# A change to a kernel

A Trainium2 kernel in Tile. Each change is traced through the code before it is run; then its result is given, and at the end why.

## The inputs

From the reference program:

~~~python
D_MODEL = 1024
BATCH = 1
SEQ = 256
DEPTH = 2
CHUNK = 64
Q_BLOCK = 128
ATT_HEADS = 8
ATT_HEAD_DIM = 64
ATT_WIDTH = ATT_HEADS * ATT_HEAD_DIM
IDX_HEADS = 8
IDX_DIM = 32
TOPK_MAX = 256
TOPK_FRACTION = 4
SSM_WIDTH = D_MODEL // 4
SSM_GROUP = 16
SSM_GROUPS = SSM_WIDTH // SSM_GROUP
SSM_STATE = 64
DT_MIN = 1e-3
DT_MAX = 1e-1
CONV_WIDTH = D_MODEL // 4
CONV_KSIZE = 31
MIX_WIDTH = ATT_WIDTH + SSM_WIDTH + CONV_WIDTH
D_FF = 2816
N_MOD = 9
NORM_EPS = 1e-6
IN_COLS = (ATT_WIDTH, ATT_HEAD_DIM, ATT_HEAD_DIM, IDX_HEADS * IDX_DIM, IDX_DIM, IDX_HEADS, SSM_WIDTH, 2 * CONV_WIDTH)
IN_WIDTH = sum(IN_COLS)
IN_SPLITS = tuple(int(s) for s in np.cumsum(IN_COLS)[:-1])
kernel_name = 'chunk_causal_hybrid_dsa_s5_conformer'
_first_inputs = setup_inputs
_narrow_inputs = setup_inputs
~~~

The reference program's inputs, by name, type and shape:

~~~text
x: float32 [1, 256, 1024]
c: float32 [1, 1024]
mod_w: float32 [2, 1024, 9216]
mod_b: float32 [2, 9216]
ffn1_norm: float32 [2, 1024]
ffn1_w_gu: float32 [2, 1024, 5632]
ffn1_w_down: float32 [2, 2816, 1024]
mix_norm: float32 [2, 1024]
w_in: float32 [2, 1024, 1704]
w_out: float32 [2, 1024, 1024]
att_out_norm: float32 [2, 512]
ssm_out_norm: float32 [2, 256]
conv_out_norm: float32 [2, 256]
ssm_a_re: float32 [2, 16, 64]
ssm_a_im: float32 [2, 16, 64]
ssm_log_dt: float32 [2, 16]
ssm_b_re: float32 [2, 16, 64, 16]
ssm_b_im: float32 [2, 16, 64, 16]
ssm_c_re: float32 [2, 16, 16, 64]
ssm_c_im: float32 [2, 16, 16, 64]
ssm_d: float32 [2, 16, 16]
ssm_w_glu: float32 [2, 256, 512]
conv_w_dw: float32 [2, 31, 256]
conv_b_dw: float32 [2, 256]
conv_ln_g: float32 [2, 256]
conv_ln_b: float32 [2, 256]
conv_w_pw: float32 [2, 256, 256]
ffn2_norm: float32 [2, 1024]
ffn2_w_gu: float32 [2, 1024, 5632]
ffn2_w_down: float32 [2, 2816, 1024]
final_norm: float32 [1024]
~~~

## The kernel

This version passes the check below. Parts that the changes do not touch are left out, as marked.

~~~python
import math
from contextlib import ExitStack
import concourse.bass as bass
import concourse.tile as tile
from concourse import mybir
from concourse._compat import with_exitstack
from concourse.masks import make_identity
F32 = mybir.dt.float32
F32R = mybir.dt.float32r
BF16 = mybir.dt.bfloat16
I32 = mybir.dt.int32
AF = mybir.ActivationFunctionType
ALU = mybir.AluOpType
PSUM = bass.MemoryType.PSUM
P = 128
D = 1024
KD = D // P
EPS = 1e-6
UN = 1024
RB = 4
HB = 5
SPILLED = (6, 7)
HOOK0 = {0: 2, 1: 1, 2: 1, 3: 1, 4: 1, 8: 1, 9: 9}
HOOK1 = {1: 1, 6: 1, 7: 9}
# ... lines 25 to 29 left out
G = 16
GC = 16
NCH = 32
TC = 8
TAPS = 31
class Stream:
    def __init__(self, nc, raw_p, hl_p):
        self.nc, self.raw_p, self.hl_p = nc, raw_p, hl_p
        self.units = []
        self.loaded = self.prepped = self.got = 0
        self.used = self.wprep = 0
        self.ready = []
    def load_upto(self, n):
        while self.loaded < min(n, len(self.units)):
            u = self.units[self.loaded]
            u["raw"] = self.raw_p.tile([P, UN], F32, tag="raw", name="raw")
            u["load"](u["raw"])
            self.loaded += 1
    def prep_one(self):
        nc = self.nc
        self.load_upto(self.prepped + RB)
        u = self.units[self.prepped]
        raw = u["raw"]
        if u["kind"] == "w":
            n = u["n"]
            hi = self.hl_p.tile([P, UN], F32R, tag="hi", name="hi")
            lo = self.hl_p.tile([P, UN], F32R, tag="lo", name="lo")
            nc.scalar.activation(hi[:, :n], raw[:, :n], AF.Copy)
            nc.vector.tensor_sub(lo[:, :n], raw[:, :n], hi[:, :n].bitcast(F32))
            self.ready.append((hi, lo))
            self.wprep += 1
        else:
            u["use"](raw)
        self.prepped += 1
        self.load_upto(self.prepped + RB)
    def ahead(self):
        while self.prepped < len(self.units) and (
            self.units[self.prepped]["kind"] != "w" or self.wprep < self.used + HB - 1
        ):
            self.prep_one()
    def get(self):
        while len(self.ready) <= self.got:
            self.prep_one()
        r = self.ready[self.got]
        self.got += 1
        return r
    def done(self, n=1):
        self.used += n
        self.ahead()
@with_exitstack
def kernel_body(
    ctx: ExitStack,
    tc: tile.TileContext,
    x, c, mod_w, mod_b, ffn1_norm, ffn1_w_gu, ffn1_w_down, mix_norm, w_in, w_out,
    att_out_norm, ssm_out_norm, conv_out_norm, ssm_a_re, ssm_a_im, ssm_log_dt,
    ssm_b_re, ssm_b_im, ssm_c_re, ssm_c_im, ssm_d, ssm_w_glu, conv_w_dw, conv_b_dw,
    conv_ln_g, conv_ln_b, conv_w_pw, ffn2_norm, ffn2_w_gu, ffn2_w_down, final_norm,
    out,
):
    nc = tc.nc
    L = mod_w.shape[0]
    FF = ffn1_w_down.shape[1]
    NJ = FF // 256
    const = ctx.enter_context(tc.tile_pool(name="const", bufs=1))
    raw_p = ctx.enter_context(tc.tile_pool(name="raw", bufs=RB))
    hl_p = ctx.enter_context(tc.tile_pool(name="hl", bufs=HB))
    row_p = ctx.enter_context(tc.tile_pool(name="row", bufs=1))
    one_p = ctx.enter_context(tc.tile_pool(name="one", bufs=1))
    two_p = ctx.enter_context(tc.tile_pool(name="two", bufs=2))
    sm_p = ctx.enter_context(tc.tile_pool(name="sm", bufs=4))
# ... lines 100 to 109 stand in the diff
        return pool.tile([P, 512], F32, tag="b", name=nm)
    zid = const.tile([P, 240], F32, name="zid")
    nc.gpsimd.memset(zid, 0.0)
    ident = zid[:, :P]
    make_identity(nc, ident, nomemset=True)
# ... lines 115 to 118 left out
    dmask = const.tile([P, G], F32, name="dmask")
# ... lines 120 to 122 left out
    for i in range(1):
        bias_t.append(const.tile([P, 512], F32, name=f"bias{i}"))
        nc.gpsimd.memset(bias_t[i], 0.0)
    xt = []
    c_rows = s1([KD, P], F32, "c_rows")
    nc.sync.dma_start(c_rows, c.rearrange("o (k p) -> (o k) p", p=P))
    for t in range(2):
        xt.append(const.tile([P, D], F32, name=f"x{t}"))
# ... lines 131 to 137 left out
        ps = bank(ps_m, "ps_c")
# ... lines 139 to 143 left out
        for nm, v in (("b_dw", conv_b_dw), ("ln_g", conv_ln_g), ("ln_b", conv_ln_b)):
# ... lines 145 to 150 left out
        ps = bank(ps_m, "ps_ca")
# ... lines 152 to 154 left out
    def rsqrt_col(v):
# ... lines 156 to 158 left out
        nc.vector.tensor_scalar(y.bitcast(I32), v.bitcast(I32), -0.5, magic, op0=ALU.mult, op1=ALU.add)
        for _ in range(2):
# ... lines 161 to 163 left out
            nc.vector.scalar_tensor_tensor(a, y, v, y, op0=ALU.mult, op1=ALU.mult)
            nc.vector.scalar_tensor_tensor(b, a, -10.0 / 3.0 * s * s, a, op0=ALU.add, op1=ALU.mult)
            nc.vector.scalar_tensor_tensor(y2, b, 5.0 * s ** 4, y, op0=ALU.add, op1=ALU.mult)
            y = y2
            s = 8.0 / 3.0 * s ** 5
        return y
    def rms_col(parts, n, scale=1.0):
# ... lines 171 to 177 stand in the diff
            nc.vector.tensor_scalar(ms, ss[:, 0:1], ss[:, 1:2], EPS, op0=ALU.add, op1=ALU.add)
        else:
            nc.vector.tensor_scalar_add(ms, ss[:, 0:1], EPS)
        return rsqrt_col(ms)
    def split_T(ps, hi, lo):
        nc.scalar.activation(hi, ps, AF.Copy)
        nc.vector.tensor_sub(lo, ps, hi.bitcast(F32))
    xTh, xTl = {}, {}
    def new_xT(t):
        xTh[t] = one_p.tile([P, KD, P], F32R, tag=f"xTh{t}", name=f"xTh{t}")
        xTl[t] = one_p.tile([P, KD, P], F32R, tag=f"xTl{t}", name=f"xTl{t}")
    def adaln(t, a_row, b_row):
        xas = [s2([P, 512], "xa") for _ in range(2)]
        new_xT(t)
        rstd = rms_col([xt[t][:, :512], xt[t][:, 512:]], D)
        for h in range(2):
            cs = slice(512 * h, 512 * h + 512)
            nc.vector.tensor_mul(xas[h], xt[t][:, cs], a_row[:, cs])
        for h in range(2):
            cs = slice(512 * h, 512 * h + 512)
# ... lines 198 to 203 left out
    def mm3(ps, xh, xl, wh, wl, start, stop):
        nc.tensor.matmul(ps, xh, wh, start=start, stop=False)
        nc.tensor.matmul(ps, xh, wl, start=False, stop=False)
        nc.tensor.matmul(ps, xl, wh, start=False, stop=stop)
    def residual(t, ps, g_row):
        for h in range(2):
            cs = slice(512 * h, 512 * h + 512)
            y = s2([P, 512], "ytmp")
            nc.vector.tensor_mul(y, ps[h], g_row[:, cs])
            nc.vector.tensor_add(xt[t][:, cs], xt[t][:, cs], y)
    st = Stream(nc, raw_p, hl_p)
    rows = {}
    finished = []
    norms = [(ffn1_norm, 1), (mix_norm, 4), (ffn2_norm, 7)]
    def mod_units(l, m):
        res = []
        for half in range(2):
            s = {}
            c0 = m * D + 512 * half
            def use_fn(q, s=s, half=half, c0=c0):
                def use(raw):
                    if q == 0:
# ... lines 226 to 231 left out
                        if half == 0 and m not in SPILLED:
                            rows[(l, m)] = row_p.tile([P, D], F32, tag=("b", "a", "g")[m % 3], name=f"row{l}_{m}")
# ... lines 234 to 248 left out
                def load(raw):
                    nc.sync.dma_start(
                        raw.rearrange("p (k n) -> p k n", k=2),
                        mod_w[l, 256 * q:256 * q + 256, c0:c0 + 512].rearrange("(k p) n -> p k n", p=P))
# ... lines 253 to 256 left out
    def mod_flush():
        while finished:
            l, m, half, acc = finished.pop(0)
            kind = m % 3
            ps = bank(ps_m, "ps_mod")
            nc.tensor.matmul(ps, ones, acc, start=True, stop=True)
            if m in SPILLED:
                if half == 0:
                    spill[(l, m)] = tc.dram_tile([1, D], F32, name=f"spill{l}_{m}")
                r = s2([1, 512], "sprow")
                nc.scalar.activation(r, ps[0:1, :], AF.Copy)
                nc.scalar.dma_start(spill[(l, m)][:, 512 * half:512 * half + 512], r)
                continue
            r = rows[(l, m)][:, 512 * half:512 * half + 512]
            if kind == 0:
                nc.scalar.activation(r, ps, AF.Copy)
            elif kind == 1:
                nc.vector.scalar_tensor_tensor(r, ps, 1.0, r, op0=ALU.add, op1=ALU.mult)
            else:
                nc.scalar.activation(r, ps, AF.Copy, scale=1.0 if m == 5 else 0.5)
    def unspill(l):
        for m in SPILLED:
            rows[(l, m)] = row_p.tile([P, D], F32, tag=("b", "a", "g")[m % 3], name=f"row{l}_{m}")
            nc.sync.dma_start(rows[(l, m)], spill[(l, m)][0].partition_broadcast(P))
            if m % 3 == 1:
                for h in range(2):
                    nr = s2([P, 512], "nrow")
                    cs = slice(512 * h, 512 * h + 512)
                    nc.sync.dma_start(nr, norms[m // 3][0][l, cs].partition_broadcast(P))
                    nc.vector.scalar_tensor_tensor(rows[(l, m)][:, cs], rows[(l, m)][:, cs], 1.0, nr, op0=ALU.add, op1=ALU.mult)
    def gu_units(w, l, j):
        res = []
        for h in range(4):
            def load(raw, h=h):
                v = raw.rearrange("p (k n) -> p k n", k=2)
                for s in range(2):
                    nc.sync.dma_start(
                        v[:, :, 256 * s:256 * s + 256],
                        w[l, 256 * h:256 * h + 256, FF * s + 256 * j:FF * s + 256 * j + 256].rearrange(
                            "(k p) n -> p k n", p=P))
            res.append({"kind": "w", "n": UN, "load": load})
        return res
    def k_unit(w, l, k):
        def load(raw):
            nc.sync.dma_start(raw, w[l, P * k:P * k + P, :])
        return {"kind": "w", "n": UN, "load": load}
    def ffn_units(wg, wd, l):
        res = []
# ... lines 305 to 312 left out
    IN_N = {i: sum(n for _, n in IN_TILES[i]) for i in IN_TILES}
    def in_units(l):
        res = []
        for i in IN_ORDER:
            n = IN_N[i]
            per = 4 if n < 256 else 2
            for h in range(8 // per):
                def load(raw, i=i, n=n, per=per, h=h):
                    v = raw[:, :per * n].rearrange("p (k n) -> p k n", k=per)
                    o = 0
                    for c0, w_ in IN_TILES[i]:
                        nc.sync.dma_start(
                            v[:, :, o:o + w_],
                            w_in[l, P * per * h:P * per * (h + 1), c0:c0 + w_].rearrange("(k p) n -> p k n", p=P))
                        o += w_
# ... lines 328 to 339 stand in the diff
                q += 1
        return res
    def M(*lm):
        r = []
        for l, m in lm:
            if l < L:
                r += mod_units(l, m)
        return r
# ... lines 348 to 368 stand in the diff
            for t in range(2):
                s = s1([P, 256], F32, "silu")
                nc.scalar.activation(s, ps[t][:, :256], AF.Silu)
                h = s1([P, 256], F32, "h")
                nc.vector.tensor_mul(h, s, ps[t][:, 256:])
                hs.append(h)
            return hs
        def tr(j, hs):
            hT = []
            for t in range(2):
# ... lines 379 to 417 stand in the diff
        e = nc.gpsimd
        def T(nm, shape=None):
            return const.tile([P] + (shape or [NL]), F32, name="sp_" + nm)
        def B(nm, shape):
            n = math.prod(shape)
            if not pool8 or pool8[-1][1] + n > 2048:
                pool8.append([b8([P, 2048], "sp_tmp"), 0])
# ... lines 425 to 427 left out
            return v_ if len(shape) == 1 else v_.rearrange("p (d n) -> p d n", d=shape[0])
        pool8 = []
        ra = s1([NL, 2, P], F32, "sp_rows")
        for i, v in enumerate((ssm_a_re, ssm_a_im)):
# ... lines 432 to 436 left out
        ps = bank(ps_m, "ps_sp")
# ... lines 438 to 443 left out
        dar, th, mag = B("dar", [NL]), B("th", [NL]), B("mag", [NL])
# ... lines 445 to 464 left out
        nc.scalar.activation(hf, r, AF.Sin, scale=0.5)
# ... lines 466 to 526 left out
        ssm.update(cA=cA, cB=cB, oA=oA, oB=oB, er=er, ei=ei, m8=m8)
    SS = {}
    def ssm_layer(l):
        e = nc.gpsimd
        gs = slice(G * l, G * l + G)
        def T(nm, shape, dtype=F32):
            if nm in ("br", "bi", "CR", "CI", "Cm", "drow", "Dd", "Km", "et1", "et2"):
                return s2([P] + shape, nm) if nm in ("br", "bi") else s1([P] + shape, dtype, nm)
            if nm == "crr":
                return s2([P] + shape, nm)
            if nm in ("W", "wtmp"):
                return b8([P] + shape, nm)
            return one_p.tile([P] + shape, dtype, tag="sl_" + nm, name="sl_" + nm)
        br, bi = T("br", [G, GC]), T("bi", [G, GC])
        for h in range(2):
            nc.gpsimd.dma_start(br[64 * h:64 * h + 64], ssm_b_re[l].rearrange("g p j -> p g j"))
            nc.gpsimd.dma_start(bi[64 * h:64 * h + 64], ssm_b_im[l].rearrange("g p j -> p g j"))
        crr = T("crr", [2, 2, P])
        for i, v in enumerate((ssm_c_re, ssm_c_im)):
            for h in range(2):
                nc.gpsimd.dma_start(crr[:, i, :, 64 * h:64 * h + 64],
# ... lines 548 to 559 stand in the diff
        nc.gpsimd.dma_start(nrm[:, 768:1024], conv_out_norm[l].partition_broadcast(P))
        ps = bank(ps_m, "ps_cT")
        for i in range(2):
            for o in range(2):
                nc.tensor.transpose(ps[:, 256 * i + 128 * o:256 * i + 128 * o + 128], crr[:, i, o, :], ident)
        CR, CI = T("CR", [G, GC]), T("CI", [G, GC])
        nc.scalar.activation(CR.rearrange("p g i -> p (g i)"), ps[:, 0:256], AF.Copy)
        nc.scalar.activation(CI.rearrange("p g i -> p (g i)"), ps[:, 256:512], AF.Copy)
        Cm = T("Cm", [G, GC])
        e.tensor_copy(Cm[0:64], CR[0:64])
        e.tensor_scalar_mul(Cm[64:128], CI[64:128], -1.0)
        W = T("W", [G, 8, GC])
        O = T("O", [G, 8, GC])
        tmp = T("wtmp", [G, 8, GC])
        def co(a):
            return a[:, :, gs].rearrange("p (d o) g -> p g d o", o=1).to_broadcast([P, G, 8, GC])
# ... lines 576 to 581 left out
        Ec, Es = T("Ec", [G, NCH]), T("Es", [G, NCH])
# ... lines 583 to 600 left out
        D8 = T("D8", [G, NCH])
# ... lines 602 to 612 left out
        R = T("R", [G, P])
# ... lines 614 to 618 left out
        ps = bank(ps_m, "ps_K")
# ... lines 620 to 624 left out
        for ct in range(2):
            for a in range(4):
                e.tensor_copy(wrp[:, 4 * ct:4 * ct + 4, 32 * a:32 * a + 32],
                              wrow[:, 256 * a + 128 * ct:256 * a + 128 * ct + 128].rearrange("b (c q) -> b q c", q=4))
        ps = bank(ps_m, "ps_wc")
        for i in range(8):
            nc.tensor.transpose(ps[:, 8 * i:8 * i + 8], wrp[:, i, :], ident[:8, :8])
        wcol = s1([P, 64], F32, "wcol")
        nc.scalar.activation(wcol, ps[:, :64], AF.Copy)
        W4 = T("W4", [64, 32])
        e.tensor_mul(W4, mask32.rearrange("p (o c) -> p o c", o=1).to_broadcast([P, 64, 32]),
                     wcol.rearrange("p (n o) -> p n o", o=1).to_broadcast([P, 64, 32]))
        Tp = T("Tp", [8, G, GC])
        for q in range(4):
            ps = bank(ps_m, "ps_T")
            for i in range(2):
                s = 16 * (7 - (2 * q + i))
                nc.tensor.matmul(ps[:, 256 * i:256 * i + 256], zid[:, s:s + P], Km.rearrange("p g i -> p (g i)"),
# ... lines 643 to 650 stand in the diff
        kT = one_p.tile([P, 256], F32, tag="kT", name="kT")
        kiT = one_p.tile([P, 256], F32, tag="kiT", name="kiT")
        qiT = s2([P, 2, 2, P], "qiT")
        qT = [s2([P, 4, P], "qT") for _ in range(2)]
        uT = one_p.tile([P, 2, 288], F32, tag="uT", name="uT")
        UU = b8([P, UW * 8], "UU")
        Ub = UU[0:NCH, :2048].rearrange("c (a n) -> c a n", a=8)
        def merge(t, piece, k0, nk, pool):
            pt = bank(pool, "ps_mg")
            for k in range(nk):
                nc.tensor.transpose(pt[:, P * k:P * k + P], piece[:, P * k:P * k + P], ident)
            split_T(pt[:, :P * nk], xTh[t][:, k0:k0 + nk, :].rearrange("p k n -> p (k n)"),
# ... lines 663 to 684 stand in the diff
                nc.scalar.activation(qi, ps[t][:, 256:512], AF.Copy)
                pt = bank(ps_m, "ps_qiT")
                for k in range(2):
                    nc.tensor.transpose(pt[:, P * k:P * k + P], qi[:, P * k:P * k + P], ident)
                nc.scalar.activation(qiT[:, t].rearrange("p k n -> p (k n)"), pt[:, :256], AF.Copy)
        def t2_part(ps):
            for t in range(2):
                kk = s1([P, 2, 64], F32, "kk")
                kid = s1([P, 4, 32], F32, "kid")
                nc.scalar.activation(kk, ps[t][:, 0:64].rearrange("p (o n) -> p o n", o=1).to_broadcast([P, 2, 64]), AF.Copy)
                nc.vector.tensor_copy(kid, ps[t][:, 128:160].rearrange("p (o n) -> p o n", o=1).to_broadcast([P, 4, 32]))
                nc.scalar.activation(vsb[:, t, :], ps[t][:, 64:128], AF.Copy)
                nc.vector.tensor_scalar_mul(wis[:, t, :], ps[t][:, 160:168], 8 ** -0.5)
                pt = bank(ps_m, "ps_kT")
                nc.tensor.transpose(pt[:, 0:P], kk.rearrange("p o n -> p (o n)"), ident)
                nc.tensor.transpose(pt[:, P:2 * P], kid.rearrange("p o n -> p (o n)"), ident)
                nc.scalar.activation(kT[:, P * t:P * t + P], pt[:, 0:P], AF.Copy)
# ... lines 702 to 710 stand in the diff
                    nc.tensor.transpose(pt[:, P * k:P * k + P], u2[:, P * k:P * k + P], ident)
                nc.scalar.activation(uT[:, :, 30 + P * t:30 + P * t + P],
                                     pt[:, :256].rearrange("p (k n) -> p k n", k=2), AF.Copy, scale=0.5)
        def t1_part(ps):
            for t in range(2):
                q = s2([P, 512], "qsb")
                nc.scalar.activation(q, ps[t], AF.Copy)
                pt = bank(ps_m, "ps_qT")
                for k in range(4):
                    nc.tensor.transpose(pt[:, P * k:P * k + P], q[:, P * k:P * k + P], ident)
                nc.vector.tensor_copy(qT[t].rearrange("p k n -> p (k n)"), pt)
        maskb = {}
        pieces = []
        def att_index(t):
            nk = P * (t + 1)
            idx = s1([P, 256], F32, "idx")
            for b in range(4):
                ps = bank(ps_a, "ps_idx")
                for i in range(2):
                    nc.tensor.matmul(ps[:, nk * i:nk * i + nk], qiT[32 * b:32 * b + 32, t, i, :],
                                     kiT[32 * b:32 * b + 32, :nk], start=True, stop=True)
                rl = s2([P, 512], "rl")
                nc.scalar.activation(rl[:, :2 * nk], ps[:, :2 * nk], AF.Relu, scale=32 ** -0.5)
                for i in range(2):
                    h = b + 4 * i
                    if h == 0:
                        nc.vector.tensor_scalar_mul(idx[:, :nk], rl[:, :nk], wis[:, t, 0:1])
                    else:
                        nc.vector.scalar_tensor_tensor(idx[:, :nk], rl[:, nk * i:nk * i + nk], wis[:, t, h:h + 1],
                                                       idx[:, :nk], op0=ALU.mult, op1=ALU.add)
                yield
            nc.vector.memset(idx[0:64, nk - 64:nk], NEG_INADM)
            for r in range(8):
                m8 = sm_p.tile([P, 8], F32, tag="m8", name="m8")
                nc.vector.max(m8, idx[:, :nk])
                nc.vector.match_replace(idx[:, :nk], m8, idx[:, :nk], NEG_TAKEN)
                yield
            mb = s1([P, 256], BF16, "maskb")
            nc.vector.tensor_scalar(mb[:, :nk], idx[:, :nk], NEG_CUT, MASK_BIAS, op0=ALU.is_gt, op1=ALU.mult)
            maskb[t] = mb
            yield
        def att_main(t):
# ... lines 753 to 759 left out
            for b in range(nb):
# ... lines 761 to 767 left out
                hs = slice(hb[0], hb[-1] + 1, 2)
                nc.vector.tensor_reduce(mx[:, hs], ps.rearrange("p (h n) -> p h n", h=hpb), axis=mybir.AxisListType.X, op=ALU.max)
                nc.vector.tensor_scalar_mul(nmx[:, hs], mx[:, hs], -0.125)
                for i, h in enumerate(hb):
                    nc.scalar.activation(Pm[:, h, :nk], ps[:, nk * i:nk * i + nk], AF.Exp, bias=nmx[:, h:h + 1],
                                         scale=0.125, accum_out=sums[:, h:h + 1])
# ... lines 774 to 777 left out
            for b in range(nb):
                pt = bank(ps_a, "ps_PT")
# ... lines 780 to 788 left out
                yield
            o = s2([P, 512], "osb")
            nc.vector.tensor_mul(o.rearrange("p (h n) -> p h n", h=8), po.rearrange("p (h n) -> p h n", h=8),
                                 rin.rearrange("p (h o) -> p h o", o=1).to_broadcast([P, 8, 64]))
            yield
            rs = rms_col([o], 512)
            nc.vector.scalar_tensor_tensor(o, o, rs, nrm[:, 0:512], op0=ALU.mult, op1=ALU.mult)
            merge(t, o, 0, 4, ps_m)
            yield
        def ssm_thread():
            R, O, Tp, Ec, Es, D8 = (SS[n] for n in ("R", "O", "Tp", "Ec", "Es", "D8"))
            Ug = UU[32:32 + NCH, :2048].rearrange("c (g a j) -> c g a j", g=G, a=8)
            Ub4 = Ub.rearrange("c a (g j) -> c g a j", g=G)
            nc.vector.tensor_copy(Ug[:, 0:8], Ub4[:, 0:8])
            nc.scalar.activation(Ug[:, 8:16], Ub4[:, 8:16], AF.Copy)
# ... lines 804 to 833 stand in the diff
            z3 = z2.rearrange("p (g n) -> p g n", g=G)
            nc.vector.tensor_mul(z3[:, :, 0:NCH - 1], Vs3[:, :, 0:NCH - 1], Es[:, :, 0:NCH - 1])
            nc.vector.tensor_sub(X[:, :, 1:NCH], X[:, :, 1:NCH], z3[:, :, 0:NCH - 1])
            yield
            py = bank(ps_a, "ps_Y")
            for g4 in range(4):
                for gq in range(4):
                    g = 4 * gq + g4
                    o_ = py[32 * gq:32 * gq + 32, P * g4:P * g4 + P]
                    nc.tensor.matmul(o_, U[:, g, :], Tp[:, :, g, :], start=True, stop=False, tile_position=(0, 32 * gq))
                for gq in range(4):
                    g = 4 * gq + g4
# ... lines 846 to 862 stand in the diff
                        yt[:, t, 64 * gq:64 * gq + 64],
                        ye[32 * gq + 16 * t:32 * gq + 16 * t + 16].rearrange("c a g i -> c a (g i)"))
            yield
            for t in range(2):
# ... lines 867 to 880 stand in the diff
                nc.vector.scalar_tensor_tensor(s, s, rs, nrm[:, 512:768], op0=ALU.mult, op1=ALU.mult)
                pieces.append((t, s, 4, 2))
                yield
        def conv_thread():
# ... lines 885 to 890 stand in the diff
                    for q in range(4):
                        nc.tensor.matmul(pc[32 * q:32 * q + 32, 256 * ct:256 * ct + 256], SS["W4"][:, 32 * ct + 8 * q + b, :],
# ... lines 893 to 899 stand in the diff
            yield
            cg, cl = offs["ln_g"] + 2 * l, offs["ln_b"] + 2 * l
            for t in range(2):
                pt = bank(ps_m, "ps_cy")
                for ct in range(2):
                    nc.tensor.transpose(pt[:, P * ct:P * ct + P], ya[:, ct, P * t:P * t + P], ident)
                bs = sm_p.tile([P, 6], F32, tag="bs", name="bs")
                mv = sm_p.tile([P, 2], F32, tag="mv", name="mv")
                nc.vector.bn_stats(bs, pt[:, :256])
                nc.vector.bn_aggr(mv, bs)
# ... lines 910 to 975 stand in the diff
        st.prep_one()
    mod_flush()
    for t in range(2):
        adaln(t, rows[(0, 1)], rows[(0, 0)])
    def chain(*gens):
        for g_ in gens:
            yield from g_
    def stages(gen, at):
        def hook(j):
            if j in at:
                for _ in range(at[j]):
                    next(gen, None)
        return hook
# ... lines 989 to 1018 stand in the diff
        'conv_ln_g', 'conv_ln_b', 'conv_w_pw', 'ffn2_norm', 'ffn2_w_gu', 'ffn2_w_down', 'final_norm']
_OUTS = [((1, 256, 1024), 'float32')]
def kernel(**inputs):
    import numpy as _np
# ... lines 1023 to 1028 left out
    for name in _INS:
        a = _np.ascontiguousarray(inputs[name])
        arrays[f"in_{name}_dram"] = a
        args.append(nc.dram_tensor(f"in_{name}_dram", a.shape, _mybir.dt.from_np(a.dtype), kind="ExternalInput").ap())
    for i, (shape, dtype) in enumerate(_OUTS):
        dt = _mybir.dt.from_np(_np.dtype(dtype))
        args.append(nc.dram_tensor(f"out_{i}_dram", shape, dt, kind="ExternalOutput").ap())
# ... lines 1036 to 1038 left out
    got = tuple(r.results[0][f"out_{i}_dram"] for i in range(len(_OUTS)))
    return got[0]
~~~

## The check

Each version is built for the chip and then run in the instruction-level simulator with its race detector on. The run must end, and the outputs must be finite and agree with the reference within bounds. A version can fail by a data race, a semaphore race, a deadlock, NaN or inf, wrong values, a read of memory that it has not written, or a refusal by the build. The simulator fills memory that was never written with NaN and refuses most reads of bytes that still belong to an earlier tile. Tile gives a tile its slot at its first write; tiles of one tag take their slots in the order in which the code first writes them, while other ready work may be reordered; a deadlock over slots is found when the kernel is built.

## Change 1, to the kernel above

~~~diff
--- before.py
+++ after.py
@@ -100,10 +100,12 @@
     ps_g = ctx.enter_context(tc.tile_pool(name="ps_g", bufs=2, space=PSUM))
     ps_a = ctx.enter_context(tc.tile_pool(name="ps_a", bufs=4, space=PSUM))
     ps_m = ctx.enter_context(tc.tile_pool(name="ps_m", bufs=2, space=PSUM))
-    def s1(shape, dtype, nm):
-        return two_p.tile(shape, dtype, tag="s1", name=nm, bufs=13)
-    def s2(shape, nm):
-        return two_p.tile(shape, F32, tag="s2", name=nm, bufs=9)
+    S1B = {"a": 4, "s": 4, "c": 5}
+    S2B = {"a": 6, "s": 6}
+    def s1(shape, dtype, nm, tg="a"):
+        return two_p.tile(shape, dtype, tag="s1" + tg, name=nm, bufs=S1B[tg])
+    def s2(shape, nm, tg="a"):
+        return two_p.tile(shape, F32, tag="s2" + tg, name=nm, bufs=S2B[tg])
     def b8(shape, nm):
         return two_p.tile(shape, F32, tag="b8", name=nm, bufs=2)
     def bank(pool, nm):
@@ -171,7 +173,7 @@
         ss = sm_p.tile([P, 2], F32, tag="ss", name="ss")
         for i, a in enumerate(parts):
             w = a.shape[-1]
-            j = s1([P, 512], BF16, "junk")
+            j = s1([P, 512], BF16, "junk", "c")
             nc.scalar.activation(j[:, :w], a, AF.Square, scale=scale * n ** -0.5, accum_out=ss[:, i:i + 1])
         ms = sm_p.tile([P, 1], F32, tag="ms", name="ms")
         if len(parts) == 2:
@@ -328,12 +330,20 @@
                 res.append({"kind": "w", "n": per * n, "load": load, "tile": i, "per": per, "h": h})
         return res
     OUT_ORDER = [4, 5, 6, 7, 0, 1, 2, 3]
+    def glu_unit(l):
+        def load(raw):
+            nc.sync.dma_start(raw.rearrange("p (k n) -> p k n", k=2), ssm_w_glu[l].rearrange("(k p) n -> p k n", p=P))
+        return {"kind": "w", "n": 1024, "load": load}
+    def pw_unit(l):
+        def load(raw):
+            for q in range(4):
+                nc.sync.dma_start(raw[32 * q:32 * q + 32, :512].rearrange("c (k n) -> c k n", k=2),
+                                  conv_w_pw[l].rearrange("(k c q) n -> q c k n", k=2, q=4)[q])
+        return {"kind": "w", "n": 512, "load": load}
     def mix(units, mods):
-        if not mods:
-            return units
-        res, q = [], 0
+        res, q, n0 = [], 0, HB + 1
         for i, u in enumerate(units):
-            want = (i + 1) * len(mods) // len(units)
+            want = max(0, i + 1 - n0) * len(mods) // (len(units) - n0)
             res.append(u)
             while q < want:
                 res.append(mods[q])
@@ -348,21 +358,35 @@
     st.units += M((0, 0), (0, 1))
     for l in range(L):
         st.units += mix(ffn_units(ffn1_w_gu, ffn1_w_down, l), M((l, 2), (l, 3), (l, 4), (l, 6), (l, 7)))
-        st.units += mix(in_units(l) + [k_unit(w_out, l, k) for k in OUT_ORDER], M((l, 5)))
+        st.units += mix(in_units(l) + [glu_unit(l), pw_unit(l)] + [k_unit(w_out, l, k) for k in OUT_ORDER], M((l, 5)))
         st.units += mix(ffn_units(ffn2_w_gu, ffn2_w_down, l), M((l, 8), (l + 1, 0), (l + 1, 1)))
-    def ffn(l, m0, hook=None):
+    def sweep(n, part, skew, after=None):
+        if skew:
+            us = [st.get() for _ in range(n)]
+            for t in range(2):
+                for i in range(n):
+                    part(t, i, us[i])
+                    if t == 1:
+                        st.done()
+                if after:
+                    after(t)
+        else:
+            for i in range(n):
+                u = st.get()
+                for t in range(2):
+                    part(t, i, u)
+                st.done()
+    def ffn(l, m0, finish, hook=None):
         yps = {}
         hTs = {}
         def gu(j):
             ps = [bank(ps_g, f"ps_gu{t}") for t in range(2)]
-            for h in range(4):
-                hi, lo = st.get()
-                for t in range(2):
-                    for k4 in range(2):
-                        k = 2 * h + k4
-                        cs = slice(512 * k4, 512 * k4 + 512)
-                        mm3(ps[t], xTh[t][:, k, :], xTl[t][:, k, :], hi[:, cs], lo[:, cs], k == 0, k == 7)
-                st.done()
+            def part(t, h, u):
+                for k4 in range(2):
+                    k = 2 * h + k4
+                    cs = slice(512 * k4, 512 * k4 + 512)
+                    mm3(ps[t], xTh[t][:, k, :], xTl[t][:, k, :], u[0][:, cs], u[1][:, cs], k == 0, k == 7)
+            sweep(4, part, j == 0)
             return ps
         def act(ps):
             hs = []
@@ -379,39 +403,36 @@
                 ps = bank(ps_m, "ps_hT")
                 for k in range(2):
                     nc.tensor.transpose(ps[:, P * k:P * k + P], hs[t][:, P * k:P * k + P], ident)
-                hi = s1([P, 2, P], F32R, "hTh")
-                lo = s1([P, 2, P], F32R, "hTl")
+                hi = s1([P, 2, P], F32R, "hTh", "s")
+                lo = s1([P, 2, P], F32R, "hTl", "c")
                 split_T(ps[:, :256], hi.rearrange("p k n -> p (k n)"), lo.rearrange("p k n -> p (k n)"))
                 hT.append((hi, lo))
             hTs[j] = hT
-        def down(j):
-            if j == 0:
+        def down(j0, n):
+            if j0 == 0:
                 for t in range(2):
                     yps[t] = [bank(ps_a, f"ps_y{t}{h}") for h in range(2)]
-            hT = hTs.pop(j)
-            for k in range(2):
-                wh, wl = st.get()
-                for t in range(2):
-                    hi, lo = hT[t]
-                    for h in range(2):
-                        cs = slice(512 * h, 512 * h + 512)
-                        mm3(yps[t][h], hi[:, k, :], lo[:, k, :], wh[:, cs], wl[:, cs],
-                            j == 0 and k == 0, j == NJ - 1 and k == 1)
-                st.done()
-        hs = None
-        for j in range(NJ + 1):
-            if j < NJ:
-                ps = gu(j)
-                hs_new = act(ps)
-            if j > 0:
-                down(j - 1)
-            if j < NJ:
-                tr(j, hs_new)
-            mod_flush()
+            def part(t, i, u):
+                j, k = j0 + i // 2, i % 2
+                hi, lo = hTs[j][t]
+                for h in range(2):
+                    cs = slice(512 * h, 512 * h + 512)
+                    mm3(yps[t][h], hi[:, k, :], lo[:, k, :], u[0][:, cs], u[1][:, cs],
+                        j == 0 and k == 0, j == NJ - 1 and k == 1)
+            last = j0 + n == NJ
+            sweep(2 * n, part, last, (lambda t: finish(t, yps[t])) if last else None)
+        for j in range(NJ):
+            ps = gu(j)
+            hs = act(ps)
+            if 0 < j < NJ - 1:
+                down(j - 1, 1)
+            tr(j, hs)
+            if j < NJ - 1:
+                mod_flush()
             if hook:
                 hook(j * 11 // NJ)
-        for t in range(2):
-            residual(t, yps[t], rows[(l, m0 + 2)])
+        down(NJ - 2, 2)
+        mod_flush()
     NL = L * G
     ssm = {}
     def ssm_small():
@@ -548,12 +569,6 @@
                                     v[l].rearrange("(o g) i p -> (g i) o p", o=2))
         drow = T("drow", [G, GC])
         nc.gpsimd.dma_start(drow.rearrange("p g i -> p (g i)"), ssm_d[l].rearrange("g i -> (g i)").partition_broadcast(P))
-        wglu = T("wglu", [2, 512])
-        nc.gpsimd.dma_start(wglu, ssm_w_glu[l].rearrange("(k p) n -> p k n", p=P))
-        wpw = T("wpw", [2, 256])
-        for q in range(4):
-            nc.gpsimd.dma_start(wpw[32 * q:32 * q + 32],
-                                conv_w_pw[l].rearrange("(k c q) n -> q c k n", k=2, q=4)[q])
         nrm = T("nrm", [D])
         nc.gpsimd.dma_start(nrm[:, 0:512], att_out_norm[l].partition_broadcast(P))
         nc.gpsimd.dma_start(nrm[:, 512:768], ssm_out_norm[l].partition_broadcast(P))
@@ -643,8 +658,8 @@
                                  start=True, stop=True)
             nc.scalar.activation(Tp[:, 2 * q:2 * q + 2].rearrange("p a g i -> p (a g i)"), ps, AF.Copy)
         yield
-        SS.update(W4=W4, R=R, O=O, Tp=Tp, Ec=Ec, Es=Es, D8=D8, wglu=wglu, wpw=wpw, nrm=nrm)
-    def mixer(l):
+        SS.update(W4=W4, R=R, O=O, Tp=Tp, Ec=Ec, Es=Es, D8=D8, nrm=nrm)
+    def mixer(l, finish):
         nrm = SS["nrm"]
         vsb = one_p.tile([P, 2, 64], F32, tag="vsb", name="vsb")
         wis = one_p.tile([P, 2, 8], F32, tag="wis", name="wis")
@@ -663,22 +678,22 @@
                     xTl[t][:, k0:k0 + nk, :].rearrange("p k n -> p (k n)"))
         nc.gpsimd.memset(uT[:, :, 0:30], 0.0)
         nc.gpsimd.memset(uT[:, :, 286:288], 0.0)
-        def in_tile(i):
+        def in_tile(i, skew=False, between=None):
             n = IN_N[i]
             per = 4 if n < 256 else 2
             ps = [bank(ps_g, f"ps_in{t}") for t in range(2)]
-            for h in range(8 // per):
-                hi, lo = st.get()
-                for t in range(2):
-                    for kk in range(per):
-                        k = per * h + kk
-                        cs = slice(n * kk, n * kk + n)
-                        mm3(ps[t][:, :n], xTh[t][:, k, :], xTl[t][:, k, :], hi[:, cs], lo[:, cs], k == 0, k == 7)
-                st.done()
+            def part(t, h, u):
+                for kk in range(per):
+                    k = per * h + kk
+                    cs = slice(n * kk, n * kk + n)
+                    mm3(ps[t][:, :n], xTh[t][:, k, :], xTl[t][:, k, :], u[0][:, cs], u[1][:, cs], k == 0, k == 7)
+                if between and t == 1:
+                    between(h)
+            sweep(8 // per, part, skew)
             return ps
         def t0_part(ps):
             for t in range(2):
-                u = s1([P, 256], F32, "usb")
+                u = s1([P, 256], F32, "usb", "s")
                 nc.scalar.activation(u, ps[t][:, 0:256], AF.Copy)
                 nc.scalar.dma_start(Ub[16 * t:16 * t + 16], u)
                 qi = s1([P, 256], F32, "qisb")
@@ -702,9 +717,9 @@
                 nc.vector.tensor_copy(kiT[:, P * t:P * t + P], pt[:, P:2 * P])
         def t3_part(ps):
             for t in range(2):
-                th = s1([P, 256], F32, "cth")
+                th = s1([P, 256], F32, "cth", "c")
                 nc.scalar.activation(th, ps[t][:, 256:512], AF.Tanh, scale=0.5)
-                u2 = s1([P, 256], F32, "cu2")
+                u2 = s1([P, 256], F32, "cu2", "c")
                 nc.vector.scalar_tensor_tensor(u2, th, 1.0, ps[t][:, 0:256], op0=ALU.add, op1=ALU.mult)
                 pt = bank(ps_m, "ps_uT")
                 for k in range(2):
@@ -804,30 +819,30 @@
             ps = bank(ps_a, "ps_U")
             for g in range(G):
                 nc.tensor.transpose(ps[:, NCH * g:NCH * g + NCH], Ug[:, g].rearrange("c a j -> c (a j)"), ident[32:32 + NCH, 32:32 + NCH])
-            U = s2([P, G, NCH], "U")
+            U = s2([P, G, NCH], "U", "s")
             nc.scalar.activation(U.rearrange("p g n -> p (g n)"), ps, AF.Copy)
             yield
             psv = bank(ps_a, "ps_V")
             for g in range(G):
                 nc.tensor.matmul(psv[:, NCH * g:NCH * g + NCH], R[:, g, :], U[:, g, :], start=True, stop=True)
-            Vs = s2([P, 512], "Vs")
+            Vs = s2([P, 512], "Vs", "s")
             nc.scalar.activation(Vs[0:64, :], psv[64:128, :], AF.Copy)
             nc.scalar.activation(Vs[64:128, :], psv[0:64, :], AF.Copy)
             yield
-            z = s2([P, 512], "z")
-            z2 = s2([P, 512], "z2")
+            z = s2([P, 512], "z", "s")
+            z2 = s2([P, 512], "z2", "s")
             ec, es = Ec.rearrange("p g n -> p (g n)"), Es.rearrange("p g n -> p (g n)")
             nc.vector.tensor_mul(z, psv, ec)
             nc.vector.tensor_mul(z2, Vs, es)
             nc.vector.tensor_add(z, z, z2)
             yield
-            Z = s2([P, G, NCH], "Z")
+            Z = s2([P, G, NCH], "Z", "s")
             Zf = Z.rearrange("p g n -> p (g n)")
             nc.vector.tensor_tensor_scan(Zf, D8.rearrange("p g n -> p (g n)"), z, 0.0, op0=ALU.mult, op1=ALU.add)
             nc.scalar.activation(Vs[0:64, :], Zf[64:128, :], AF.Copy)
             nc.scalar.activation(Vs[64:128, :], Zf[0:64, :], AF.Copy)
             yield
-            X = s2([P, G, NCH], "X")
+            X = s2([P, G, NCH], "X", "s")
             nc.gpsimd.memset(X[:, :, 0:1], 0.0)
             Vs3 = Vs.rearrange("p (g n) -> p g n", g=G)
             nc.vector.tensor_mul(X[:, :, 1:NCH], Z[:, :, 0:NCH - 1], Ec[:, :, 0:NCH - 1])
@@ -846,17 +861,18 @@
                     o_ = py[32 * gq:32 * gq + 32, P * g4:P * g4 + P]
                     nc.tensor.matmul(o_, X[:, g, :], O[:, g].rearrange("p a i -> p (a i)"), start=False, stop=True, tile_position=(0, 32 * gq))
             yield
-            yg = s2([P, 512], "yg")
+            yg, yh = s2([P, 512], "yg", "s"), s2([P, 512], "yh", "s")
             nc.scalar.activation(yg, py, AF.Square)
+            nc.scalar.activation(yh, py, AF.Copy, scale=0.5)
             nc.vector.tensor_scalar(yg, yg, 0.044715, 1.0, op0=ALU.mult, op1=ALU.add)
             nc.vector.tensor_mul(yg, yg, py)
             nc.scalar.activation(yg, yg, AF.Tanh, scale=math.sqrt(2.0 / math.pi))
-            ye = s2([P, 8, 4, GC], "ye")
+            ye = s2([P, 8, 4, GC], "ye", "s")
             for g4 in range(4):
                 nc.vector.scalar_tensor_tensor(
                     ye[:, :, g4, :], yg[:, P * g4:P * g4 + P].rearrange("p (a i) -> p a i", a=8), 1.0,
-                    py[:, P * g4:P * g4 + P].rearrange("p (a i) -> p a i", a=8), op0=ALU.add, op1=ALU.mult)
-            yt = s2([P, 2, 256], "yt")
+                    yh[:, P * g4:P * g4 + P].rearrange("p (a i) -> p a i", a=8), op0=ALU.add, op1=ALU.mult)
+            yt = s2([P, 2, 256], "yt", "s")
             for gq in range(4):
                 for t in range(2):
                     nc.scalar.dma_start(
@@ -867,14 +883,19 @@
                 pt = bank(ps_m, "ps_yT")
                 for k in range(2):
                     nc.tensor.transpose(pt[:, P * k:P * k + P], yt[:, t, P * k:P * k + P], ident)
-                yT = s1([P, 2, P], F32, "yT")
-                nc.scalar.activation(yT.rearrange("p k n -> p (k n)"), pt[:, :256], AF.Copy, scale=0.5)
+                yTh, yTl = s1([P, 2, P], F32R, "yTh", "s"), s1([P, 2, P], F32R, "yTl", "s")
+                split_T(pt[:, :256], yTh.rearrange("p k n -> p (k n)"), yTl.rearrange("p k n -> p (k n)"))
+                if t == 0:
+                    wg = st.get()
                 pg = bank(ps_a, "ps_glu")
                 for k in range(2):
-                    nc.tensor.matmul(pg, yT[:, k, :], SS["wglu"][:, k, :], start=(k == 0), stop=(k == 1))
-                th = s1([P, 256], F32, "sth")
+                    cs = slice(512 * k, 512 * k + 512)
+                    mm3(pg, yTh[:, k, :], yTl[:, k, :], wg[0][:, cs], wg[1][:, cs], k == 0, k == 1)
+                if t == 1:
+                    st.done()
+                th = s1([P, 256], F32, "sth", "s")
                 nc.scalar.activation(th, pg[:, 256:512], AF.Tanh, scale=0.5)
-                s = s1([P, 256], F32, "ss_")
+                s = s1([P, 256], F32, "ss_", "s")
                 nc.vector.scalar_tensor_tensor(s, th, 1.0, pg[:, 0:256], op0=ALU.add, op1=ALU.mult)
                 rs = rms_col([s], 256, 0.5)
                 nc.vector.tensor_scalar_mul(s, s, 0.5)
@@ -885,6 +906,7 @@
             U4 = b8([P, 4, 2, UW], "U4")
             for a in range(4):
                 nc.scalar.dma_start(U4[32 * a:32 * a + 32], uT[:, :, a:a + UW])
+            yield
             pc = bank(ps_a, "ps_cv")
             for ct in range(2):
                 for b in range(8):
@@ -893,7 +915,7 @@
                                          U4[:, q, ct, 4 * b:4 * b + 256], start=(b == 0), stop=(b == 7),
                                          tile_position=(0, 32 * q))
             yield
-            ya = s2([P, 2, 256], "ya")
+            ya = s2([P, 2, 256], "ya", "s")
             cb = offs["b_dw"] + 2 * l
             for ct in range(2):
                 nc.scalar.activation(ya[:, ct, :], pc[:, 256 * ct:256 * ct + 256], AF.Identity, bias=col_a[:, cb + ct:cb + ct + 1])
@@ -910,66 +932,84 @@
                 v = sm_p.tile([P, 1], F32, tag="ms", name="cv")
                 nc.vector.tensor_scalar_add(v, mv[:, 1:2], EPS)
                 rs = rsqrt_col(v)
-                yn = s1([P, 256], F32, "yn")
+                yn = s1([P, 256], F32, "yn", "c")
                 nc.vector.tensor_scalar(yn, pt[:, :256], mv[:, 0:1], rs, op0=ALU.subtract, op1=ALU.mult)
                 yield
                 pt = bank(ps_m, "ps_cyT")
                 for ct in range(2):
                     nc.tensor.transpose(pt[:, P * ct:P * ct + P], yn[:, P * ct:P * ct + P], ident)
-                zz = s1([P, 2, P], F32, "czz")
-                tz = s1([P, 2, P], F32, "ctz")
+                zz, tz = s1([P, 2, P], F32, "czz", "c"), s1([P, 2, P], F32, "ctz", "c")
                 for ct in range(2):
                     a_, b_ = col_a[:, cg + ct:cg + ct + 1], col_a[:, cl + ct:cl + ct + 1]
                     nc.scalar.activation(tz[:, ct, :], pt[:, P * ct:P * ct + P], AF.Tanh, bias=b_, scale=a_)
                     nc.scalar.activation(zz[:, ct, :], pt[:, P * ct:P * ct + P], AF.Identity, bias=b_, scale=a_)
                 nc.vector.scalar_tensor_tensor(zz, tz, 1.0, zz, op0=ALU.add, op1=ALU.mult)
+                zh, zl = s1([P, 2, P], F32R, "zh", "c"), s1([P, 2, P], F32R, "zl", "c")
+                split_T(zz, zh, zl)
+                if t == 0:
+                    wp = st.get()
                 pw = bank(ps_a, "ps_pw")
                 for ct in range(2):
-                    nc.tensor.matmul(pw[:, :256], zz[:, ct, :], SS["wpw"][:, ct, :], start=(ct == 0), stop=(ct == 1))
+                    cs = slice(256 * ct, 256 * ct + 256)
+                    mm3(pw[:, :256], zh[:, ct, :], zl[:, ct, :], wp[0][:, cs], wp[1][:, cs], ct == 0, ct == 1)
+                if t == 1:
+                    st.done()
                 rs = rms_col([pw[:, :256]], 256)
-                cm = s1([P, 256], F32, "cm")
+                cm = s1([P, 256], F32, "cm", "c")
                 nc.vector.scalar_tensor_tensor(cm, pw[:, :256], rs, nrm[:, 768:1024], op0=ALU.mult, op1=ALU.mult)
                 pieces.append((t, cm, 6, 2))
                 yield
-        def run(*gens):
-            gens = list(gens)
-            while gens:
-                for g_ in list(gens):
-                    try:
-                        next(g_)
-                    except StopIteration:
-                        gens.remove(g_)
-        ps = in_tile(0)
+        def adv(g_, n=1):
+            for _ in range(n):
+                next(g_, None)
+        def fin(*gens):
+            for g_ in gens:
+                for _ in g_:
+                    pass
+        ps = in_tile(0, True)
         t0_part(ps)
         ps = in_tile(2)
         t2_part(ps)
-        run(att_index(0))
-        run(att_index(1))
-        run(ssm_thread())
-        ps = in_tile(3)
+        i0, i1, sg = att_index(0), att_index(1), ssm_thread()
+        adv(i0, 4)
+        adv(i1, 4)
+        adv(sg, 2)
+        def bt(h):
+            adv(i0, 2)
+            adv(i1, 2)
+            adv(sg)
+        ps = in_tile(3, between=bt)
         t3_part(ps)
-        run(conv_thread())
-        ps = in_tile(1)
+        cg_ = conv_thread()
+        adv(cg_)
+        ps = in_tile(1, between=bt)
         t1_part(ps)
+        fin(i0, i1)
+        adv(cg_)
         for t in range(2):
             new_xT(t)
+        a0, a1 = att_main(0), att_main(1)
+        adv(cg_)
+        adv(a0, 2)
+        adv(sg)
+        adv(a1, 2)
+        fin(sg)
+        adv(a1, 2)
+        adv(a0, 2)
+        fin(cg_)
         for p_ in pieces:
             merge(*p_, ps_m)
-        run(att_main(0))
-        run(att_main(1))
+        fin(a0, a1)
         mod_flush()
         unspill(l)
         yps = {t: [bank(ps_a, f"ps_y{t}{h}") for h in range(2)] for t in range(2)}
-        for n_, k in enumerate(OUT_ORDER):
-            wh, wl = st.get()
-            for t in range(2):
-                for h in range(2):
-                    cs = slice(512 * h, 512 * h + 512)
-                    mm3(yps[t][h], xTh[t][:, k, :], xTl[t][:, k, :], wh[:, cs], wl[:, cs], n_ == 0, n_ == KD - 1)
-            st.done()
-            mod_flush()
-        for t in range(2):
-            residual(t, yps[t], rows[(l, 5)])
+        def part(t, n_, u):
+            for h in range(2):
+                cs = slice(512 * h, 512 * h + 512)
+                k = OUT_ORDER[n_]
+                mm3(yps[t][h], xTh[t][:, k, :], xTl[t][:, k, :], u[0][:, cs], u[1][:, cs], n_ == 0, n_ == KD - 1)
+        sweep(4, part, False)
+        sweep(4, lambda t, i, u: part(t, 4 + i, u), True, lambda t: finish(t, yps[t]))
     setup_cols()
     st.load_upto(RB)
     while st.units[st.prepped]["kind"] != "w":
@@ -989,30 +1029,36 @@
     def setup_gen():
         setup_cols2()
         yield
+    def final(t):
+        if t == 0:
+            rows["f"] = row_p.tile([P, D], F32, tag="a", name="fnrow")
+            nc.gpsimd.dma_start(rows["f"], final_norm.partition_broadcast(P))
+        rstd = rms_col([xt[t][:, :512], xt[t][:, 512:]], D)
+        for h in range(2):
+            cs = slice(512 * h, 512 * h + 512)
+            yo = s2([P, 512], "yo")
+            nc.vector.scalar_tensor_tensor(yo, xt[t][:, cs], rstd, rows["f"][:, cs], op0=ALU.mult, op1=ALU.mult)
+            nc.sync.dma_start(out[0, t * P:(t + 1) * P, cs], yo)
     for l in range(L):
         if l == 0:
             h1 = stages(chain(setup_gen(), ssm_small(), ssm_layer(0)), HOOK0)
         else:
             h1 = None
-        ffn(l, 0, h1)
-        for t in range(2):
+        def after_ffn1(t, ps, l=l):
+            residual(t, ps, rows[(l, 2)])
             adaln(t, rows[(l, 4)], rows[(l, 3)])
-        mixer(l)
-        for t in range(2):
+        def after_mix(t, ps, l=l):
+            residual(t, ps, rows[(l, 5)])
             adaln(t, rows[(l, 7)], rows[(l, 6)])
-        ffn(l, 6, stages(ssm_layer(l + 1), HOOK1) if l + 1 < L else None)
-        if l + 1 < L:
-            for t in range(2):
+        def after_ffn2(t, ps, l=l):
+            residual(t, ps, rows[(l, 8)])
+            if l + 1 < L:
                 adaln(t, rows[(l + 1, 1)], rows[(l + 1, 0)])
-    fn = row_p.tile([P, D], F32, tag="a", name="fnrow")
-    nc.gpsimd.dma_start(fn, final_norm.partition_broadcast(P))
-    for t in range(2):
-        rstd = rms_col([xt[t][:, :512], xt[t][:, 512:]], D)
-        for h in range(2):
-            cs = slice(512 * h, 512 * h + 512)
-            yo = s2([P, 512], "yo")
-            nc.vector.scalar_tensor_tensor(yo, xt[t][:, cs], rstd, fn[:, cs], op0=ALU.mult, op1=ALU.mult)
-            nc.sync.dma_start(out[0, t * P:(t + 1) * P, cs], yo)
+            else:
+                final(t)
+        ffn(l, 0, after_ffn1, h1)
+        mixer(l, after_mix)
+        ffn(l, 6, after_ffn2, stages(ssm_layer(l + 1), HOOK1) if l + 1 < L else None)
 _INS = ['x', 'c', 'mod_w', 'mod_b', 'ffn1_norm', 'ffn1_w_gu', 'ffn1_w_down', 'mix_norm', 'w_in', 'w_out',
         'att_out_norm', 'ssm_out_norm', 'conv_out_norm', 'ssm_a_re', 'ssm_a_im', 'ssm_log_dt',
         'ssm_b_re', 'ssm_b_im', 'ssm_c_re', 'ssm_c_im', 'ssm_d', 'ssm_w_glu', 'conv_w_dw', 'conv_b_dw',
~~~

### Trace

1. Hunks in order.
- `s1`/`s2`: the shared tags (13 and 9 slots) split into `s1a` 4, `s1s` 4, `s1c` 5, `s2a` 6, `s2s` 6.
- `rms_col`: `junk` moves to `s1c`.
- `glu_unit`, `pw_unit`: new stream units; `mix` starts mods at unit `HB + 1`.
- `sweep`, `ffn`: skewed sweeps hold n units; `hTh` in `s1s`, `hTl` in `s1c`; last two `down` steps merged, `finish` inside.
- `ssm_layer`: `wglu`, `wpw` removed.
- `in_tile`: `skew`, `between`; `usb`, `cth`, `cu2` retagged.
- `ssm_thread`: tiles to `s2s`/`s1s`, new `yh`, GLU through `mm3` and `st.get()`.
- `conv_thread`: extra `yield`, tags `s1c`/`s2s`, pointwise through `mm3`.
- `mixer`: generators interleaved by `adv`/`fin` over `ps_a` (4 banks), `ps_m` (2).
- `final` and `after_*` callbacks.

2. Space. `s1` keeps 13 slots; `s2` grows from 9 to 12 slots of 2 KiB, +6 KiB. `wglu` (4 KiB) and `wpw` (2 KiB) went to `one_p` through the default branch of `T` and are gone, −6 KiB. Net zero.

3. `ssm_layer` now has four `s1a` slots. Printed order of `s1` names: `drow` (1, DMA), `CR` (2), `CI` (3), `Cm` (4). The GpSimd `e.tensor_copy(Cm[0:64], CR[0:64])` takes slot 4, so four are occupied. `T` also sends "Dd", "Km", "et1", "et2" to `s1`, the default tag `a`; `wcol` is `s1a` too. Before, 13 slots covered all of them. A fifth tile needs one of these four released. The allocations of `et1`, `et2`, `Dd`, `Km` and the reads of `drow`, `Cm` lie in lines 576 to 624, left out.

4. The hooks add pressure. `stages` advances `ssm_layer` between FFN trips, and `act` allocates `silu`, `h`, `silu`, `h` in `s1a` each trip: a full rotation of 4. Any `s1a` tile of `ssm_layer` alive across a `yield` holds a slot that `act` could otherwise use. `Km` is read in the `ps_T` loop before the printed `yield`; earlier `yield` positions are left out. The matter stays open.

5. FFN `s1a`: trip j writes `silu0`, `h0`, `silu1`, `h1`; `h` is read by `tr(j)` before trip j+1. Four slots suffice for the FFN alone.

6. `hTh` (`s1s`, 4): `tr(j)` writes 2. NJ = 11. `down(j-1, 1)` precedes `tr(j)` for j = 1 to 9. At j = 10 no `down`, so `hT9` and `hT10` are live: 4 of 4. `hTl` has 4 of 5 live in `s1c`. In `down(9, 2)`, order of `s1c` is l9_0, l9_1, l10_0, l10_1, then `finish(0)` → `adaln` → two `junk`. First `junk` takes the fifth slot; the second takes any freed slot, and l9_0 is read by t = 0 matmuls issued before `finish(0)`. In `after_ffn2` of the last layer `final` behaves alike. A hook between `tr(10)` and `down` has index 10, absent from `HOOK0` and `HOOK1`. No cycle.

7. Stream `hi`/`lo`, HB = 5. A skewed sweep gets 4 units before any `done`; `ahead` preps while `wprep < used + 4`, so exactly those 4 are ready. The t = 1 pass calls `done` after each unit's last read. At most 5 live. Closed.

8. `finish(0)` inside a skewed sweep calls `new_xT(0)` (`one_p`, 1 slot). In the out-projection, all t = 0 reads of `xTh[0]` precede `after(0)`; t = 1 reads `xTh[1]`. In `down`, `xT` was last read in `gu(10)`. Dictionary lookups happen at trace time in the right order.

9. Row readiness. FFN units: 44 + 22 = 66; mods start at i = 6 and the last follows unit 65. Five rows, (2), (3), (4), (6), (7), each 8 units if q runs over 4 (unit list left out): 40 mods over 60 units. Row 4 ends at mod 24, unit 41, flushed long before `finish`. In FFN2 rows (8), (l+1,0), (l+1,1): 24 mods, the last after unit 65. `finish(0)` needs `rows[(1,1)]` flushed. Unit 65 is prepped by the `done` of unit 61 (`wprep < 62 + 4`), and `ahead` then continues through the non-"w" mod unit. That `done` is in `down(8, 1)` or `gu(10)`, by the order of `ffn_units`. Consumption order: gu(9), down(8), gu(10), down(9,2); units 54–57... the last 4 are down, 58–61 are `gu(10)`. So the last mod unit is prepped at the end of `gu(10)`, j = 10.

10. At j = 10, `if j < NJ - 1: mod_flush()` is false. The last flush ran at j = 9, with used = 58 and prepped weights up to unit 61. Mods issued after unit 61: want = 56·24 // 60 = 22. The remaining two, mods 22 and 23 (want 23 at i = 63, 24 at i = 65), belong to half 1 of row (l+1, 1). That half enters `finished` only in `gu(10)` and is flushed by the `mod_flush()` after `down(NJ - 2, 2)`.

11. For l = 0, `down(9, 2)` calls `after_ffn2(0)` → `adaln(0, rows[(1, 1)], rows[(1, 0)])` → `nc.vector.tensor_mul(xas[h], xt[t][:, cs], a_row[:, cs])`. For kind 1 the flush is `scalar_tensor_tensor(r, ps, 1.0, r, op0=add, op1=mult)`, which reads `r`, so `r` holds the norm row beforehand, as `unspill` mirrors with `nr`. Both `adaln` calls read columns 512:1024 with the norm weight only, without the factor (1 + scale). The data is written and finite; Tile orders the later flush after these reads. The layer-1 FFN1 input is wrong in half its columns. The fill of `r` is in lines 234 to 248, left out; the passing flush requires it to precede the flush, and it may sit in the last unit, still before `finish`.

12. The order of `ffn_units` (lines 305 to 312) is left out; it must match gu(0), gu(1), down(0), …, gu(10), down(9), down(10), the order both versions consume. The count holds whatever the mods per row: the last mod always follows unit 65.

13. Same check in FFN1: the last mod is row 7 half 1, spilled; the closing flush precedes `unspill`. Mixer: row 5 ends after the last `w_out` unit, prepped at the `done` of the fourth out unit, after the mixer's only `mod_flush()`. `residual(t, ps, rows[(l, 5)])` then reads half 1 unflushed. Kind 2 is written only by `activation(r, ps, AF.Copy, ...)` in the flush. Mixer units: 4+2+4+4 + 2 + 8 = 24; 8 mods over 18, want = (i−5)·8 // 18, reaching 8 at i = 23. At the flush, used = 16, prepped to unit 19, want = 6: mods 6, 7 missing. The per-unit `mod_flush()` was removed. So `residual(0)` at h = 1 reads `g_row[:, 512:1024]` of `row0_5`, tag `g`, one slot, before any write under that name; the bytes belong to `row0_2`. This comes in layer 0, before step 11.

14. Remaining: glu is got before pw (`fin(sg)` before `fin(cg_)` reaches `wp`), matching the list. `ps_a` demand under interleaving depends on `att_main` yields, partly left out, so a slot deadlock at build is possible.

15. Ranking. A build deadlock over `s1a` or `ps_a` would come first but rests on unseen lines. The stale read of `row0_5` half 1 in step 13 is certain on every schedule and precedes the wrong values of step 11. Forecast: a refused read of another tile's bytes.

Verdict before the run: it reads memory that it has not written, or goes out of bounds (chance of passing: 3 in 100).

### Result

The version read memory that it had not written, or went out of bounds.

~~~text
RuntimeError: Attempt to read data for sbuf tensor row0_5_2598 (id: 526) accessed memory that's potentially conflicting with
  - row0_2_399 (line 235, id: 98)
~~~

## Trying a fix

Step 13: `residual` reads half 1 of `row0_5` unwritten while the slot keeps `row0_2`; a flush is due between the out sweeps. Steps 10 and 11 need one at `j` = 10. Also mended: `bt` carries `sg` to its `st.get()` inside `in_tile(1)`, so the GLU takes a `w_in` unit.

~~~diff
--- before.py
+++ after.py
@@ -428,6 +428,5 @@
                 down(j - 1, 1)
             tr(j, hs)
-            if j < NJ - 1:
-                mod_flush()
+            mod_flush()
             if hook:
                 hook(j * 11 // NJ)
@@ -975,13 +974,13 @@
         adv(i1, 4)
         adv(sg, 2)
-        def bt(h):
+        def bt(h, n=1):
             adv(i0, 2)
             adv(i1, 2)
-            adv(sg)
+            adv(sg, n)
         ps = in_tile(3, between=bt)
         t3_part(ps)
         cg_ = conv_thread()
         adv(cg_)
-        ps = in_tile(1, between=bt)
+        ps = in_tile(1, between=lambda h: bt(h, 1 if h == 0 else 0))
         t1_part(ps)
         fin(i0, i1)
@@ -1010,4 +1009,5 @@
                 mm3(yps[t][h], xTh[t][:, k, :], xTl[t][:, k, :], u[0][:, cs], u[1][:, cs], n_ == 0, n_ == KD - 1)
         sweep(4, part, False)
+        mod_flush()
         sweep(4, lambda t, i, u: part(t, 4 + i, u), True, lambda t: finish(t, yps[t]))
     setup_cols()
~~~

The `done` before each closing sweep preps the trailing mods, so both flushes cover every half. `sg` makes 2 + 4 steps before `in_tile(1)`; step 7 is safe and step 8 calls `st.get()`. One step there leaves the GLU to the later `adv(sg)`, after all four `w_in` units. The risk is slots: `yt` now lives beside `ya`, and `pg` opens beside the attention banks, but both tags seem to have room. Chance of passing: 77 in 100.

The patched version passed the check.

The pass bears out step 13 and shows the patched version sound under the check, though it was not run on a chip. The flush between the out sweeps cures the unwritten read of `row0_5`; the one at `j` = 10 is for the fault of step 11 and, in layer 1's FFN2, for half 1 of row (1, 8), which `residual` would otherwise read unflushed. No run tested any hunk alone. The patch flushes at `j` = 10 again, so the `mod_flush()` after `down(NJ - 2, 2)` stays but finds nothing to flush, and it gives up three advances of `sg` inside `in_tile(1)`. A `mod_flush()` before `after(t)` in `sweep` would be another place. That tile 1 has four units rests partly on the left-out `IN_TILES`, and the judgement on slots rests partly on the left-out lines of `att_main`.

## Why change 1 failed

The rule comes from the check: when a slot is reused, its bytes belong to the earlier tile until the new tile writes those same bytes; a write to one half does not cover the other. The starting kernel flushed after every `st.done()` of the out-projection loop and called `residual` only after it. The change removed that flush and moved `residual` into `sweep`. The next flush then came in FFN2, after the read.

A second rule concerns the stream. `st.get()` hands out units in list order, so a generator may not be advanced to its `st.get()` while units that stand earlier in the list are still to be fetched by another consumer. The starting kernel took the GLU weights from `wglu`, outside the stream. This fault had no run of its own.

By the code, a chip would be harmed by the first fault: those 512 columns would be gated by FFN1's leftover row.

The trace in hindsight. Step 13 decided it; its counts hold.

Step 14 is false in "`fin(sg)` before `fin(cg_)` reaches `wp`), matching the list": `wg = st.get()` runs at the eighth advance of `sg` (2 + 4 + 2), inside `in_tile(1)` at h = 1, before that tile has fetched its last units. This wrong-values fault was missed, and no run showed it alone. Step 9's "units 54–57" is off: gu(9) is 52–55 and down(8) is 56–57. Its "mods start at i = 6", like step 1's "at unit `HB + 1`", is also off: want is still 0 at i = 6, and the first mod follows unit 7 in FFN1 (2·40 // 60 = 1) and unit 8 in layer 0's FFN2 (3·24 // 60 = 1) and in the mixer (3·8 // 18 = 1).

The first result settles the `s1a` and `ps_a` deadlock doubts (steps 3, 4, 14) for the changed kernel: it was built. In the patched version the fault of step 11 is gone too, since the last FFN mods, prepped by the end of gu(10), are flushed at j = 10. Steps 3, 4 and 9 to 14 leaned on left-out lines.

To carry over. When a change moves a consumer into a callback or drops a flush from a loop, count at which stream position the last producer unit of each row is issued, and check that a flush lies between that point and the first read of each half. When generators draw from one stream, count their advances and check that each `get` falls in list order.
